# A change to a kernel

A Trainium2 kernel in Tile for eight cores. Each change is traced through the code before it is run; then its result is given, and at the end why.

## The inputs

From the reference program:

~~~python
D_MODEL = 2048
BATCH = 1
SEQ = 256
DEPTH = 1
N_MIXERS = 4
N_META = 16
D_FF = 5632
DEEPNORM_ALPHA = (2 * DEPTH) ** 0.25
DEEPNORM_BETA = (8 * DEPTH) ** -0.25
LN_EPS = 1e-5
RWKV_HEAD_DIM = 64
RWKV_HEADS = D_MODEL // RWKV_HEAD_DIM
RWKV_DECAY_LORA = max(32, int(round(1.8 * D_MODEL ** 0.5 / 32)) * 32)
RWKV_AAA_LORA = max(32, int(round(1.8 * D_MODEL ** 0.5 / 32)) * 32)
RWKV_GATE_LORA = max(32, int(round(0.6 * D_MODEL ** 0.8 / 32)) * 32)
RWKV_GN_EPS = 64e-5
RG_BLOCKS = 16
D_RNN = ((4 * D_MODEL // 3) // (RG_BLOCKS * 8)) * RG_BLOCKS * 8
RG_BLOCK_DIM = D_RNN // RG_BLOCKS
RG_C = 8.0
CONV_W = 4
FOX_HEAD_DIM = 128
FOX_HEADS = D_MODEL // FOX_HEAD_DIM
FOX_BLOCK = 128
ML_HEADS = 8
ML_QK = D_MODEL // 2
ML_V = D_MODEL
ML_DQK = ML_QK // ML_HEADS
ML_DV = ML_V // ML_HEADS
ML_CHUNK = 64
ML_EPS = 1e-6
kernel_name = 'hybrid_interleaved_rwkv7_rglru_fox_mlstm'
~~~

The reference program's inputs, by name, type and shape, before any split over the cores:

~~~text
x: bfloat16 [1, 256, 2048]
meta_tokens: bfloat16 [16, 2048]
ln_g: bfloat16 [1, 3, 2048]
ln_b: bfloat16 [1, 3, 2048]
ffn_in: bfloat16 [1, 2, 2048, 11264]
ffn_out: bfloat16 [1, 2, 5632, 2048]
rwkv_mix: bfloat16 [6, 2048]
rwkv_w_rkv: bfloat16 [3, 2048, 2048]
rwkv_w0: bfloat16 [2048]
rwkv_w1: bfloat16 [2048, 96]
rwkv_w2: bfloat16 [96, 2048]
rwkv_a0: bfloat16 [2048]
rwkv_a1: bfloat16 [2048, 96]
rwkv_a2: bfloat16 [96, 2048]
rwkv_g1: bfloat16 [2048, 256]
rwkv_g2: bfloat16 [256, 2048]
rwkv_k_k: bfloat16 [2048]
rwkv_k_a: bfloat16 [2048]
rwkv_r_k: bfloat16 [32, 64]
rwkv_gn_g: bfloat16 [2048]
rwkv_gn_b: bfloat16 [2048]
rwkv_w_o: bfloat16 [2048, 2048]
rg_w_in: bfloat16 [2048, 5376]
rg_conv_w: bfloat16 [4, 2688]
rg_conv_b: bfloat16 [2688]
rg_w_a: bfloat16 [16, 168, 168]
rg_b_a: bfloat16 [2688]
rg_w_x: bfloat16 [16, 168, 168]
rg_b_x: bfloat16 [2688]
rg_lambda: bfloat16 [2688]
rg_w_o: bfloat16 [2688, 2048]
fox_w_in: bfloat16 [2048, 6160]
fox_b_f: bfloat16 [16]
fox_w_o: bfloat16 [2048, 2048]
ml_w_in: bfloat16 [2048, 6160]
ml_b_if: bfloat16 [2, 8]
ml_norm_g: bfloat16 [2048]
ml_w_o: bfloat16 [2048, 2048]
~~~

## The kernel

This version passes the check below. Parts that the changes do not touch are left out, as marked.

~~~python
import numpy as np
import ml_dtypes
import concourse.bass as bass
import concourse.tile as tile
from concourse import mybir
BF = mybir.dt.bfloat16
F32 = mybir.dt.float32
I32 = mybir.dt.int32
ACT = mybir.ActivationFunctionType
ALU = mybir.AluOpType
AX = mybir.AxisListType
GRP = [list(range(8))]
ALPHA = 2.0 ** 0.25
CW = float(np.exp(-0.5) * 0.5)
A8 = ("core_a", "core_b", "hbm")
FF = 704
def input_shard_spec():
    return {
        "ffn_out": (None, None, A8, None),
        "rwkv_w_rkv": (None, None, A8),
        "rwkv_w0": (A8,),
        "rwkv_w2": (None, A8),
        "rwkv_a0": (A8,),
        "rwkv_a2": (None, A8),
        "rwkv_g2": (None, A8),
        "rwkv_k_k": (A8,),
        "rwkv_k_a": (A8,),
        "rwkv_r_k": (A8, None),
        "rwkv_gn_g": (A8,),
        "rwkv_gn_b": (A8,),
        "rwkv_w_o": (A8, None),
    }
# ... lines 33 to 58 left out
def kernel(tc, ins, outs):
# ... lines 60 to 66 left out
    with es:
        W = es.enter_context(tc.sbuf_pool(name="wts", bufs=1))
        K = es.enter_context(tc.sbuf_pool(name="keep", bufs=1))
        T = es.enter_context(tc.sbuf_pool(name="tmp", bufs=2))
        U = es.enter_context(tc.sbuf_pool(name="once", bufs=1))
        O = es.enter_context(tc.sbuf_pool(name="over", bufs=1))
        SL = es.enter_context(tc.sbuf_pool(name="slots", bufs=1))
        PS = es.enter_context(tc.psum_pool(name="ps", bufs=8))
        def psum(dt=F32):
            return PS.tile([128, 512 if dt == F32 else 1024], dt, name="ps")
        def slot(tag, shape):
            return SL.tile(shape, BF, name="slot_" + tag, tag="slot_" + tag)
        cst = K.tile([128, carr.shape[1]], BF, name="cst")
        def C(name):
            o, n = coff[name]
            return cst[:, o:o + n]
# ... lines 83 to 89 left out
        ffn_w = {}
        def load_ffn_in(f, which):
            wi = ins["ffn_in"]
            ffn_w.setdefault(f, [None, None, None])
            for w in which:
                n, off = (384, 0) if w == 0 else (320, 384)
                t = W.tile([128, 16, 2, n], BF, name="win_" + "ab"[w])
                ffn_w[f][w] = t
                step = 4 if f == 0 else 2
                for q in range(0, 16, step):
                    for g in range(2):
                        src = wi[0, f, q * 128:(q + step) * 128, bass.ds(pid_s * FF + (g * 5632 + off), n)]
                        nc.sync.dma_start(out=t[:, q:q + step, g, :], in_=src.rearrange("(c p) n -> p c n", p=128))
        def load_ffn_out(f):
            wo = O.tile([128, 11, 1024], BF, name="wout%d" % f, offset=0)
            src = ins["ffn_out"][0, f]
            wv4 = wo[:, 0:10, :].rearrange("p (q a) n -> p a q n", a=2)
            for n0, n1 in ((0, 384), (384, 768), (768, 1024)):
                for a in range(2):
                    m0, m1 = a * 1024 + n0, a * 1024 + n1
                    nc.sync.dma_start(out=wv4[:, a, :, n0:n1], in_=src[0:640, m0:m1].rearrange("(q p) n -> p q n", p=128))
                    nc.sync.dma_start(out=wo[64 * a:64 * a + 64, 10, n0:n1], in_=src[640:704, m0:m1])
            ffn_w[f][2] = wo
# ... lines 113 to 115 left out
        rows = K.tile([128, 256], BF, name="rows")
# ... lines 117 to 125 left out
        lw = K.tile([128, 16, 448], BF, name="lw")
        w1, a1, g1 = lw[:, :, 0:96], lw[:, :, 96:192], lw[:, :, 192:448]
        wrkv = [K.tile([128, 16, 256], BF, name="wrkv%d" % s) for s in range(3)]
        w2e = K.tile([97, 256], BF, name="w2e")
        a2e = K.tile([97, 256], BF, name="a2e")
        g2 = K.tile([128, 2, 256], BF, name="g2")
        gng = K.tile([128, 256], BF, name="gng")
        gnb = K.tile([128, 256], BF, name="gnb")
        q = nc.sync
        wo_ = K.tile([128, 2, 2048], BF, name="wo_")
# ... lines 136 to 138 left out
        def load_rkv(k):
            for c0 in range(0, 16, 4):
                q.dma_start(out=wrkv[k][:, c0:c0 + 4], in_=ins["rwkv_w_rkv"][k, c0 * 128:c0 * 128 + 512].rearrange("(c p) n -> p c n", p=128))
# ... lines 142 to 151 left out
        ident = C("ident")
# ... lines 153 to 167 left out
        def xpose_b():
            for c0 in range(0, 16, 4):
                pt = psum(BF)
                for i in range(4):
                    cs_ = slice((c0 + i) * 128, (c0 + i + 1) * 128)
                    nc.tensor.transpose(pt[:, i * 128:i * 128 + 128], xt[1][:, cs_], ident)
                nc.scalar.copy(h0B[:, c0:c0 + 4, :, 1:17], pt[:, 0:512].rearrange("p (c r j) -> p c r j", c=4, j=16))
        xpose_a()
        def halos_a(tA, eng):
            eng.tensor_copy(tA[:, :, 1:8, 0:1], tA[:, :, 0:7, 16:17])
            eng.tensor_copy(tA[:, :, 0:1, 0:1], tA[:, :, 7:8, 18:19])
            eng.tensor_copy(tA[:, :, 1:8, 19:20], tA[:, :, 0:7, 18:19])
            eng.memset(tA[:, :, 0:1, 19:20], 0.0)
        def halos_b(tA, tB, eng):
            eng.tensor_copy(tB[:, :, 1:8, 0:1], tB[:, :, 0:7, 16:17])
            eng.tensor_copy(tB[:, :, 0:1, 0:1], tA[:, :, 7:8, 16:17])
        pp = psum(BF)
        mixT = K.tile([128, 96], F32, name="mixT")
        parT = K.tile([128, 102], F32, name="parT")
        nc.tensor.transpose(pp[:, 0:96], rows1, ident[0:96, 0:96])
        nc.tensor.transpose(pp[:, 128:230], rows2, ident[0:102, 0:102])
        nc.vector.tensor_copy(mixT[:], pp[:, 0:96])
        nc.vector.tensor_copy(parT[:], pp[:, 128:230])
        ka2 = K.tile([128, 4], F32, name="ka2")
        nc.vector.tensor_scalar(out=ka2[:, 0:2], in0=parT[:, 98:100], scalar1=0.5, scalar2=None, op0=ALU.mult)
        nc.vector.tensor_scalar(out=ka2[:, 2:4], in0=parT[:, 98:100], scalar1=-0.5, scalar2=1.0, op0=ALU.mult, op1=ALU.add)
        def ffn_in(wt, groups, kouter, phases=(0, 1)):
            ntot = sum(g[1] for g in groups)
            def evac(kt, gp, up, rows, go, uo):
                th = T.tile([128, 272], F32, name="th")
                t1 = th
                gsl, usl = slice(go, go + rows), slice(uo, uo + rows)
                nc.scalar.activation(out=th[0:rows, :ntot], in_=gp[gsl, :ntot], func=ACT.Tanh, scale=0.5)
                nc.vector.scalar_tensor_tensor(out=t1[0:rows, :ntot], in0=th[0:rows, :ntot], scalar=1.0, in1=gp[gsl, :ntot], op0=ALU.add, op1=ALU.mult)
                o = 0
                for (rf, n, of) in groups:
                    dst = of(kt, slice(0, rows))
                    a, b = t1[0:rows, o:o + n], up[usl, o:o + n]
                    if len(dst.shape) == 3:
                        a = a.rearrange("p (r j) -> p r j", r=8)
                        b = b.rearrange("p (r j) -> p r j", r=8)
                    nc.vector.tensor_tensor(out=dst, in0=a, in1=b, op=ALU.mult)
                    if rows == 64:
                        dst = of(kt, slice(64, 128))
                        nc.vector.tensor_tensor(out=dst, in0=a, in1=b, op=ALU.mult)
                    o += n
            def mm(ps, lhsT, c):
                o = 0
                for (rf, n, of) in groups:
                    if isinstance(lhsT, list):
                        for i, l in enumerate(lhsT):
                            nc.tensor.matmul(ps[64 * i:64 * i + 64, o:o + n], lhsT=l, rhs=rf(c), start=(c == 0 and o == 0), stop=(c == 15), skip_group_check=True)
                    else:
                        nc.tensor.matmul(ps[:, o:o + n], lhsT=lhsT, rhs=rf(c), start=(c == 0 and o == 0), stop=(c == 15), skip_group_check=True)
                    o += n
            tiles = []
            for m in range(3):
                tiles.append((0, m, lambda c, m=m: wt[0][:, c, 0, m * 128:(m + 1) * 128], lambda c, m=m: wt[0][:, c, 1, m * 128:(m + 1) * 128]))
            for m in range(2):
                tiles.append((1, 3 + m, lambda c, m=m: wt[1][:, c, 0, m * 128:(m + 1) * 128], lambda c, m=m: wt[1][:, c, 1, m * 128:(m + 1) * 128]))
            tiles.append((1, 5, lambda c: [wt[1][:, c, 0, 256:320], wt[1][:, c, 1, 256:320]], None))
            for ph in phases:
                tl = [t for t in tiles if t[0] == ph]
                if kouter:
                    pss = [[psum() for w in t[2:] if w is not None] for t in tl]
                    for qd in range(4):
                        for t, pl in zip(tl, pss):
                            for w, ps in zip(t[2:], pl):
                                for c in range(qd * 4, qd * 4 + 4):
                                    mm(ps, w(c), c)
                    for t, pl in zip(tl, pss):
# ... lines 239 to 242 left out
                else:
                    for t in tl:
# ... lines 245 to 255 left out
                        else:
                            evac(t[1], pl[0], pl[0], 64, 0, 64)
        def out_proj(src, ncol, ktiles, per):
            n = 8 * ncol
            for c0 in range(0, 8, per):
                nn = min(per, 8 - c0)
                pss = [psum(), psum()]
                for i in range(nn):
                    for k, (lf, rhs) in enumerate(ktiles):
                        for b in range(2):
                            c = c0 + i + 8 * b
                            nc.tensor.matmul(pss[b][:, i * n:(i + 1) * n], lhsT=lf(c), rhs=rhs(c), start=(k == 0), stop=(k == len(ktiles) - 1))
                    yield 130 * len(ktiles), 0
                for b in range(2):
                    dst = src[:, :, c0 + 8 * b:c0 + 8 * b + nn, :].rearrange("p s c j -> p c s j")
                    sv = pss[b][:, 0:nn * n].rearrange("p (c s j) -> p c s j", c=nn, s=8)
                    if b:
                        nc.vector.tensor_copy(dst, sv)
                    else:
                        nc.scalar.copy(dst, sv)
        def a2a(src, ncol, stream, tag):
            rc = slot(tag, [128, 8, 16 * ncol])
            with tc.collective(replica_groups=GRP, shared_outs=[rc[:]], sems=1, stream=stream) as cc:
                (r,) = cc.sems
                inc = cc.remote_dma_broadcast_einops(rc[:], src[:].rearrange("p s c j -> p (s c j)"), remote_sem=r, rearrange="R p (S f) -> S p R f")
                cc.wait_inc(r, inc, acquire=[rc[:]])
            return rc
        def gather(dst, src, stream):
            with tc.collective(replica_groups=GRP, shared_outs=[dst], sems=1, stream=stream) as cc:
                (r,) = cc.sems
                inc = cc.remote_dma_broadcast_einops(dst, src, remote_sem=r, repeat="R p f -> S p R f")
                cc.wait_inc(r, inc, acquire=[dst])
        lock = [0]
        def newton(x, y, p, n):
            xh = T.tile([128, 32], F32, name="nwx")
            t = T.tile([128, 32], F32, name="nwt")
            xh, t = xh[0:p, 0:n], t[0:p, 0:n]
            nc.vector.tensor_scalar(out=y.bitcast(I32), in0=x.bitcast(I32), scalar1=-0.5, scalar2=float(0x5F3759DF), op0=ALU.mult, op1=ALU.add)
            nc.vector.tensor_scalar(out=xh, in0=x, scalar1=-0.5, scalar2=None, op0=ALU.mult)
            for _ in range(2):
                nc.vector.tensor_tensor(out=t, in0=y, in1=y, op=ALU.mult)
                nc.vector.tensor_tensor(out=t, in0=t, in1=xh, op=ALU.mult)
                nc.vector.scalar_tensor_tensor(out=y, in0=t, scalar=1.5, in1=y, op0=ALU.add, op1=ALU.mult)
        def bc(ap, n):
            return ap.unsqueeze(len(ap.shape)).to_broadcast(list(ap.shape) + [n])
        def ln_own(rc, res, ncol, idt, li, hf, hb):
            while lock[0]:
                yield None
            lock[0] = 1
            w = 16 * ncol
            ps = psum()
            for r in range(8):
                nc.tensor.matmul(ps[:, 0:w], lhsT=idt, rhs=rc[:, r, :], start=(r == 0), stop=(r == 7))
            z = U.tile([128, 16, ncol], F32, name="z")
            zz = U.tile([128, 16, 2, ncol], BF, name="zz")
            nc.vector.scalar_tensor_tensor(out=z[:], in0=res, scalar=ALPHA, in1=ps[:, 0:w].rearrange("p (c j) -> p c j", c=16), op0=ALU.mult, op1=ALU.add)
            nc.scalar.activation(out=zz[:, :, 1, :], in_=z[:], func=ACT.Square)
            nc.vector.tensor_copy(zz[:, :, 0, :], z[:])
            yield 1000, 1800
            st = psum()
            for c in range(16):
                nc.tensor.matmul(st[:, 0:2 * ncol], lhsT=C("ones"), rhs=zz[:, c, :, :], start=(c == 0), stop=(c == 15))
            sm = T.tile([128, 4, 32], F32, name="sm")
            m2, var, rstd = sm[:, 0, 0:ncol], sm[:, 1, 0:ncol], sm[:, 2, 0:ncol]
            nc.scalar.activation(out=m2, in_=st[:, 0:ncol], func=ACT.Square)
            nc.vector.tensor_tensor(out=z[:], in0=z[:], in1=st[:, 0:ncol].unsqueeze(1).to_broadcast([128, 16, ncol]), op=ALU.subtract)
            nc.vector.scalar_tensor_tensor(out=var, in0=st[:, ncol:2 * ncol], scalar=1e-5, in1=m2, op0=ALU.add, op1=ALU.subtract)
            newton(var, rstd, 128, ncol)
            nc.vector.tensor_tensor(out=z[:], in0=z[:], in1=bc(parT[:, li * 16:li * 16 + 16], ncol), op=ALU.mult)
            rb = rstd.unsqueeze(1).to_broadcast([128, 16, ncol])
            nc.vector.tensor_tensor(out=z[:], in0=z[:], in1=rb, op=ALU.mult)
            bb = bc(parT[:, 48 + li * 16:48 + li * 16 + 16], ncol)
            if hb is not None:
                nc.vector.tensor_tensor(out=hb, in0=z[:], in1=bb, op=ALU.add)
            if hf is not None:
                nc.gpsimd.tensor_tensor(out=hf, in0=z[:], in1=bb, op=ALU.add)
            lock[0] = 0
            yield 600, 4000
        hidA = K.tile([128, 6, 8, 20], BF, name="hidA")
        hidB = K.tile([128, 6, 8, 17], BF, name="hidB")
        resA = K.tile([128, 16, 20], BF, name="resA")
        resB = K.tile([128, 16, 17], BF, name="resB")
        pmask = K.tile([128, 8], F32, name="pmask")
        pm = K.tile([128, 1], F32, name="pm")
        def kt_list(wo, hid, n):
            flat = (lambda a: a.rearrange("p r j -> p (r j)")) if len(hid.shape) == 4 else (lambda a: a)
            l = []
            for k in range(5):
                l.append((lambda c, k=k: wo[:, 2 * k + c // 8, (c % 8) * 128:(c % 8) * 128 + 128], lambda c, k=k: flat(hid[:, k])))
            hs = lambda c: slice(64 * (c // 8), 64 * (c // 8) + 64)
            l.append((lambda c: wo[hs(c), 10, (c % 8) * 128:(c % 8) * 128 + 128], lambda c: flat(hid[hs(c), 5])))
            return l
# ... lines 348 to 360 left out
        def ffn1_b():
            yield from ffn_in(ffn_w[0], [(lambda c: h0B[:, c, :, 1:17], 128, lambda kt, rows: hidB[rows, kt, :, 1:17])], False)
            halos_b(hidA, hidB, nc.vector)
            B.src = slot("s2", [128, 8, 16, 17])
            yield from out_proj(B.src, 17, kt_list(ffn_w[0][2], hidB, 136), 3)
        Sst = K.tile([128, 2, 64], F32, name="Sst")
        otiles = {}
        otop = [0]
        def mk(name, shape, dt=BF, g=None, alias=None):
            if g is B:
                key = alias or name
                nb = (int(np.prod(shape[1:])) * (4 if dt == F32 else 2) + 31) // 32 * 32
                if key not in otiles:
                    otiles[key] = (otop[0], nb)
                    otop[0] += nb
                assert nb <= otiles[key][1]
                return O.tile(shape, dt, name="b_" + name, offset=otiles[key][0])
            if name[:2] in ("XX", "wv"):
                return T.tile(shape, dt, name=name)
            return U.tile(shape, dt, name=name)
        def level(name, shape, g, i):
            return mk(name + ("_%d" % (i % 2) if g is B and name[:2] == "XX" else ""), shape, g=g)
        wmix = [None]
        def mix_weights(k):
            if wmix[0] is None:
                wmix[0] = W.tile([128, 3, 16, 256], BF, name="win_a")
            for c in range(16):
                sc_ = mixT[:, k * 16 + c:k * 16 + c + 1]
                if c % 3 == 2:
                    nc.scalar.activation(out=wmix[0][:, k, c, :], in_=wrkv[k][:, c, :], func=ACT.Copy, scale=sc_)
                else:
                    nc.vector.tensor_scalar(out=wmix[0][:, k, c, :], in0=wrkv[k][:, c, :], scalar1=sc_, scalar2=None, op0=ALU.mult)
        def rwkv_front(g):
            g.nd = nd = g.ncol - 2 if g.name == "A" else g.ncol - 1
            n = 8 * nd
            g.n = n
            rc = a2a(g.src, g.ncol, g.name, "s3" if g is A else "s4")
            g.hf = K.tile([128, 16, g.ncol], F32, name="hf" + g.name)
            yield 0, 5000
            hb = U.tile([128, 16, g.ncol], BF, name="hb")
            yield from ln_own(rc, g.res, g.ncol, C("ident4"), 0, g.hf[:], hb[:])
            xx = U.tile([128, 16, nd], BF, name="xx")
            nc.vector.tensor_tensor(out=xx[:, :, 0:16], in0=hb[:, :, 0:16], in1=hb[:, :, 1:17], op=ALU.subtract)
            if g.name == "A":
                nc.vector.scalar_tensor_tensor(out=xx[:, :, 16:17], in0=hb[:, :, 19:20], scalar=pm[:, 0:1], in1=hb[:, :, 17:18], op0=ALU.mult, op1=ALU.subtract)
                nc.vector.tensor_tensor(out=xx[:, :, 17:18], in0=hb[:, :, 17:18], in1=hb[:, :, 18:19], op=ALU.subtract)
            hd = hb[:, :, 1:1 + nd]
            g.hg = slot("s1" if g is A else "s2", [128, 8, 16 * g.ncol])
            g.xg = slot("s3" if g is A else "s4", [128, 8, 16 * nd])
            tr = [(g.hg, hb[:]), (g.xg, xx[:])]
            with tc.collective(replica_groups=GRP, shared_outs=[d[:] for d, _ in tr], sems=2, stream=g.name) as cc:
                incs = [cc.remote_dma_broadcast_einops(d[:], v.rearrange("p c j -> p (c j)"), remote_sem=sm_, repeat="R p f -> S p R f") for sm_, (d, v) in zip(cc.sems, tr)]
                for sm_, inc, (d, _) in zip(cc.sems, incs, tr):
                    cc.wait_inc(sm_, inc, acquire=[d[:]])
            xs = U.tile([128, 3, 16, nd], BF, name="xs")
            def mix(s, eng):
                t = T.tile([128, 16, nd], BF, name="mx")
                eng.tensor_tensor(out=t[:], in0=xx[:], in1=bc(mixT[:, s * 16:s * 16 + 16], nd), op=ALU.mult)
                eng.tensor_tensor(out=xs[:, s - 3], in0=t[:], in1=hd, op=ALU.add)
            for s in (3, 4, 5):
                mix(s, nc.vector)
            if g is A:
                mix_weights(1)
            yield 0, 3000
            lp = psum()
            for s, w, m0, mm_, o in ((3, w1, 0, 96, 0), (4, a1, 0, 96, 1), (5, g1, 0, 128, 2), (5, g1, 128, 128, 3)):
                for c in range(16):
                    nc.tensor.matmul(lp[0:mm_, o * nd:(o + 1) * nd], lhsT=w[:, c, m0:m0 + mm_], rhs=xs[:, s - 3, c, :], start=(c == 0), stop=(c == 15))
                yield 500, 0
            lt = U.tile([128, 4, nd], BF, name="lt")
            nc.gpsimd.memset(lt[96:128, 0:2, :], 1.0)
            nc.scalar.activation(out=lt[0:96, 0, :], in_=lp[0:96, 0:nd], func=ACT.Tanh)
            nc.vector.tensor_copy(lt[0:96, 1, :], lp[0:96, nd:2 * nd])
            tg = T.tile([128, 2, nd], F32, name="tg%d" % nd)
            nc.scalar.activation(out=tg[:], in_=lp[:, 2 * nd:4 * nd].rearrange("p (q j) -> p q j", q=2), func=ACT.Tanh, scale=0.5)
            nc.vector.tensor_scalar(out=lt[:, 2:4, :], in0=tg[:], scalar1=0.5, scalar2=0.5, op0=ALU.mult, op1=ALU.add)
            g.LG = K.tile([128, 8, 4 * nd], BF, name="LG" + g.name)
            gather(g.LG[:], lt[:].rearrange("p c j -> p (c j)"), g.name + "L")
            if g is A:
                mix_weights(0)
                mix_weights(2)
            yield 0, 0
        def tview(g, dst, srcps):
            n = g.n
            if g.name == "A":
                sv = srcps[:, 0:2 * n].rearrange("p (h r j) -> p h r j", h=2, r=8)
                yield dst[:, :, 16:144].rearrange("p h (r j) -> p h r j", r=8), sv[:, :, :, 0:16]
                yield dst[:, :, 0:16].rearrange("p h (r j) -> p h r j", r=8), sv[:, :, :, 16:18]
            else:
                yield dst, srcps[:, 0:2 * n].rearrange("p (h t) -> p h t", h=2)
        def proj(g, s, main_only=False):
            ps = psum()
            hg = g.hg[:].rearrange("p r (c j) -> p r c j", c=16)
            xg = g.xg[:].rearrange("p r (c j) -> p r c j", c=16)
            jn = 16 if main_only else g.nd
            n = 8 * jn
            for part in range(2):
                for h in range(2):
                    for c in range(16):
                        hs = slice(h * 128, (h + 1) * 128)
                        lhsT = wmix[0][:, s, c, hs] if part else wrkv[s][:, c, hs]
                        rhs = xg[:, :, c, 0:jn] if part else hg[:, :, c, 1:1 + jn]
                        nc.tensor.matmul(ps[:, h * n:(h + 1) * n], lhsT=lhsT, rhs=rhs, start=(part + h + c == 0), stop=(part == 1 and c == 15), skip_group_check=True)
                    yield 1100, 0
            return ps
        def lora2(g, we, idx):
            ps = psum()
            nd, n = g.nd, g.n
            for h in range(2):
                nc.tensor.matmul(ps[:, h * n:(h + 1) * n], lhsT=we[0:97, h * 128:(h + 1) * 128], rhs=g.LG[0:97, :, idx * nd:(idx + 1) * nd], start=True, stop=True)
            return ps
        one = K.tile([128, 144], BF, name="one")
        nc.gpsimd.memset(one[:], 1.0)
        def rwkv_elem(g):
            n, nm = g.n, g.name
            kps = yield from proj(g, 1)
            kraw = mk("kraw", [128, 2, n])
            for d, s in tview(g, kraw[:], kps):
                nc.scalar.copy(d, s)
            if g is B:
                while not thw_free[0]:
                    yield None
            wps = lora2(g, w2e, 0)
            thw = U.tile([128, 2, n], F32, name="thw", tag="thw")
            for d, s in tview(g, thw[:], wps):
                nc.scalar.activation(out=d, in_=s, func=ACT.Tanh, scale=0.5)
            aps_ = lora2(g, a2e, 1)
            tha = mk("tha", [128, 2, n])
            for d, s in tview(g, tha[:], aps_):
                nc.scalar.activation(out=d, in_=s, func=ACT.Tanh, scale=0.5)
            kx = mk("kx", [128, 2, n])
            for h in range(2):
                nc.vector.tensor_scalar(out=kx[:, h], in0=kraw[:, h], scalar1=parT[:, 96 + h:97 + h], scalar2=None, op0=ALU.mult)
            kx2 = mk("kx2", [128, 2, n])
            nc.vector.tensor_tensor(out=kx2[:], in0=kx[:], in1=kx[:], op=ALU.mult)
            yield 150, 600
            nt = n // 2
            ssp = psum()
            for i in range(2):
                for h in range(2):
                    nc.tensor.matmul(ssp[0:nt, i * 4 + 2 * h:i * 4 + 2 * h + 2], lhsT=kx2[:, h, i * nt:(i + 1) * nt], rhs=C("bo"), start=True, stop=True)
            sst = mk("sst", [128, 16], F32)
            rs = mk("rs", [128, 8])
            nc.vector.tensor_scalar(out=sst[0:nt, 0:8], in0=ssp[0:nt, 0:8], scalar1=1e-12, scalar2=None, op0=ALU.add)
            newton(sst[0:nt, 0:8], sst[0:nt, 8:16], nt, 8)
            rsx = mk("rsx", [128, 8, 64])
# ... lines 507 to 534 left out
            for d, s in tview(g, g.vT[:], vps):
                nc.scalar.copy(d, s)
            yield 0, 0
            gp = psum()
            nd = g.nd
            lgm = mk("lgm", [128, 2, 128])
            nc.gpsimd.tensor_copy(lgm[:].rearrange("p q (r j) -> p q r j", r=8), g.LG[:].rearrange("p r (q j) -> p q r j", q=4)[:, 2:4, :, 0:16])
            for q_ in range(2):
                nc.tensor.matmul(gp[:, 0:256], lhsT=lgm[:, q_, :], rhs=g2[:, q_, :], start=(q_ == 0), stop=(q_ == 1))
            g.gate = mk("gate" + nm, [128, 256])
            nc.scalar.copy(g.gate[:], gp[:, 0:256])
        sready, thw_free = [False, False], [False]
        def chunk(g, tag, off, n, first, last, needY):
            cs = g.cs
            d = mk("d1", [128, 2, n + 1], F32, g=g) if g is B else U.tile([128, 2, n + 1], F32, name="d" + tag, tag="thw" if n == 128 else "dm")
# ... lines 550 to 552 left out
            nc.scalar.activation(out=E1[:], in_=d[:], func=ACT.Exp, scale=-CW)
            nc.scalar.activation(out=E2[:], in_=d[:], func=ACT.Exp, scale=CW)
            if g is A and n == 128:
                thw_free[0] = True
            sl = slice(off, off + n)
            al = mk("al" + tag, [128, 2, n], g=g)
            be = mk("be" + tag, [128, 2, n], g=g)
# ... lines 560 to 575 left out
            XY, AK, RR = [], [], []
            def sc(ps, o, lh, rh, rows, h):
                nc.tensor.matmul(ps[0:n, o * n:(o + 1) * n], lhsT=lh[rows, h, :], rhs=rh[rows, h, :], start=True, stop=True)
# ... lines 579 to 590 left out
            XX = []
# ... lines 592 to 639 left out
            V = tm["V"]
            def px_init():
                r = []
                for par in range(2):
                    px = psum()
                    nc.tensor.matmul(px[0:n, 0:4 * n], lhsT=ident[0:n, 0:n], rhs=XX[par][0:n].rearrange("p k h t -> p (k h t)"), start=True, stop=False, skip_group_check=True)
                    r.append(px)
                return r
            pxs = px_init()
            lv, li = 2, 1
            while lv < n:
# ... lines 651 to 663 left out
                for par in range(2):
# ... lines 665 to 674 left out
                    if par:
                        nc.scalar.copy(x[0:n, 1], pv[:, 1])
                    else:
                        nc.vector.tensor_copy(x[0:n, 1], pv[:, 1])
                    XX[par] = x
                yield 500, 800
                lv *= 2
                li += 1
            if not first:
                while not sready[0 if g is A else 1]:
                    yield None
                S0 = mk("S0" + tag, [128, 2, 64], F32, g=g)
                S0b = mk("S0b" + tag, [128, 2, 64], g=g)
                nc.vector.tensor_tensor(out=S0[:], in0=Sst[:], in1=E2[:, :, 0:1].to_broadcast([128, 2, 64]), op=ALU.mult)
                nc.vector.tensor_copy(S0b[:], S0[:])
            Ub = mk("Ub" + tag, [128, 2, 2, 64], g=g)
            def ev(par, o, i_):
                if par:
                    nc.scalar.copy(o, i_)
                else:
                    nc.vector.tensor_copy(o, i_)
# ... lines 696 to 719 left out
            if not last:
                pS = psum()
                for par in range(2):
                    for h in range(2):
                        o = pS[64 * par:64 * par + 64, h * 64:(h + 1) * 64]
                        nc.tensor.matmul(o, lhsT=tm["bt"][0:n, 2 * h + par, :], rhs=Ub[0:n, par, h, :], start=True, stop=False)
                        nc.tensor.matmul(o, lhsT=tm["ktk"][0:n, 2 * h + par, :], rhs=V[0:n, 2 * h + par, :], start=False, stop=True)
                pSv = pS[:, 0:128].rearrange("p (h v) -> p h v", h=2)
                gout = E1[:, :, n:n + 1].to_broadcast([128, 2, 64])
                if first:
                    nc.vector.tensor_tensor(out=Sst[:], in0=pSv, in1=gout, op=ALU.mult)
                else:
                    nc.vector.tensor_tensor(out=S0[:], in0=S0[:], in1=pSv, op=ALU.add)
                    nc.vector.tensor_tensor(out=Sst[:], in0=S0[:], in1=gout, op=ALU.mult)
                sready[0 if first else 1] = True
            yield 300, 500
            if not needY:
                return
            gg = mk("gg" + tag, [128, 4, 64], g=g)
            vb = mk("vb" + tag, [128, 4, 64], g=g)
            fl = lambda a: a.rearrange("p h v -> p (h v)")
            nc.gpsimd.tensor_tensor(out=fl(gg[:]), in0=gng[:], in1=g.gate[:], op=ALU.mult)
            nc.gpsimd.tensor_tensor(out=vb[:], in0=V[:], in1=bc(bon[:], 64), op=ALU.mult)
            nc.gpsimd.tensor_tensor(out=fl(vb[:]), in0=fl(vb[:]), in1=gnb[:], op=ALU.add)
            nc.gpsimd.tensor_tensor(out=fl(vb[:]), in0=fl(vb[:]), in1=g.gate[:], op=ALU.mult)
            yt = mk("yt" + tag, [128, 4, 64], F32, g=g, alias="d1")
# ... lines 746 to 774 left out
            yo = mk("yo" + tag, [128, 256], g=g)
            nc.vector.tensor_tensor(out=yo[:], in0=fl(yt[:]), in1=fl(vb[:]), op=ALU.add)
            tp = psum(BF)
            for h in range(2):
                nc.tensor.transpose(tp[:, h * 128:(h + 1) * 128], yo[:, h * 128:(h + 1) * 128], ident)
            yield 200, 800
            g.yT = K.tile([128, 2, 128], BF, name="yT" + g.name)
            nc.scalar.copy(g.yT[:], tp[:, 0:256].rearrange("p (h t) -> p h t", h=2))
        h3 = K.tile([128, 16, 32], BF, name="h3")
        def mixer_out(g):
            s2 = slot("s1" if g is A else "s2", [128, 8, 16, 16])
            yield from out_proj(s2, 16, [(lambda c, k=k: wo_[:, k, c * 128:(c + 1) * 128], lambda c, k=k: g.yT[:, k, :]) for k in range(2)], 4)
            rc = a2a(s2, 16, g.name, "s3" if g is A else "s4")
            g.h2f = K.tile([128, 16, 16], F32, name="h2f" + g.name)
            h2b = U.tile([128, 16, 16], BF, name="h2b")
            yield 0, 5000
            yield from ln_own(rc, g.hf[:, :, 1:17], 16, C("ident"), 1, g.h2f[:], h2b[:])
            g.h2 = slot("s1" if g is A else "s2", [128, 8, 256])
            gather(g.h2[:], h2b[:].rearrange("p c j -> p (c j)"), g.name)
            yield 0, 3500
        def ffn2_in(g):
            g.hid2 = K.tile([128, 6, 128], BF, name="hid" + g.name)
            h2v = g.h2[:].rearrange("p r (c j) -> p r c j", c=16)
            yield from ffn_in(ffn_w[1], [(lambda c: h2v[:, :, c, :], 128, lambda kt, rows: g.hid2[rows, kt, :])], False, (1, 0))
        def ffn2_out(g, o):
            s3 = slot("s3" if g is A else "s4", [128, 8, 16, 16])
            yield from out_proj(s3, 16, kt_list(ffn_w[1][2], g.hid2, 128), 4)
            rc = a2a(s3, 16, g.name, "s1" if g is A else "s2")
            yield 0, 5000
            yield from ln_own(rc, g.h2f[:], 16, C("ident4"), 2, None, h3[:, :, o:o + 16])
        A, B = Grp(), Grp()
        A.name, A.ncol, A.res = "A", 20, resA[:]
        B.name, B.ncol, B.res = "B", 17, resB[:]
        st8 = {}
        def wait(flag):
            while flag not in st8:
                yield None
        def chain_a():
            yield from rwkv_front(A)
            yield from rwkv_elem(A)
            yield from chunk(A, "m", 0, 16, True, False, False)
            yield from chunk(A, "1", 16, 128, False, False, True)
            yield from mixer_out(A)
            yield from wait("win_a2")
            yield from ffn2_in(A)
            yield from wait("wout2")
            yield from ffn2_out(A, 0)
        def chain_b():
            prio[1] = 2
            yield from ffn1_b()
            prio[1] = 0
            load_ffn_in(1, (1,))
            nc.sync.dma_start(out=wo_[:], in_=ins["rwkv_w_o"].rearrange("(c p) n -> p c n", p=128))
            yield from rwkv_front(B)
            yield from rwkv_elem(B)
            load_ffn_in(1, (0,))
            st8["win_a2"] = True
            yield from chunk(B, "1", 0, 128, False, True, True)
            load_ffn_out(1)
            st8["wout2"] = True
            yield from mixer_out(B)
            yield from ffn2_in(B)
            yield from ffn2_out(B, 16)
        prio = [1, 2]
        def weave(gens):
            vt = [0.0] * len(gens)
            live = list(range(len(gens)))
            pe = 0.0
            while live:
                order = sorted(live, key=lambda i: (max(vt[i], pe), prio[i]))
                for i in order:
                    try:
                        r = next(gens[i])
                    except StopIteration:
                        live.remove(i)
                        break
                    if r is None:
                        continue
                    t = max(vt[i], pe)
                    pe = t + r[0]
                    vt[i] = pe + r[1]
                    break
                else:
                    raise RuntimeError("all chains wait")
        for _ in ffn1_a():
            pass
        ET = mybir.EngineType
        with tc.manual_schedule(engines={ET.PE, ET.Activation, ET.DVE, ET.Pool}):
            weave([chain_a(), chain_b()])
        tp = psum(BF)
        for c in range(16):
            qd, cc_ = c // 4, c % 4
            nc.tensor.transpose(tp[32 * qd:32 * qd + 32, cc_ * 128:(cc_ + 1) * 128], h3[:, c, :], ident)
        ob = K.tile([128, 512], BF, name="ob")
        nc.scalar.copy(ob[:], tp[:, 0:512])
        og = W.tile([128, 8, 512], BF, name="win_a")
        gather(og[:], ob[:], "O")
        o2 = outs[0].rearrange("b s d -> (b s) d")
        for qd in range(4):
            for gi in range(2):
                eng = nc.sync if gi == 0 else nc.scalar
                p0 = 32 * qd + 16 * gi
                dst = o2[128 * gi:128 * gi + 128, qd * 512:(qd + 1) * 512].rearrange("(r t) d -> t r d", t=16)
                eng.dma_start(out=dst, in_=og[p0:p0 + 16, :, :])
~~~

## The check

Each version is built for the chip and then run in the instruction-level simulator with its race detector on. The run must end, and the outputs must be finite and agree with the reference within bounds. A version can fail by a data race, a semaphore race, a deadlock, NaN or inf, wrong values, a read of memory that it has not written, or a refusal by the build. The simulator fills memory that was never written with NaN and refuses most reads of bytes that still belong to an earlier tile. Tile gives a tile its slot at its first write; tiles of one tag take their slots in the order in which the code first writes them, while other ready work may be reordered; a deadlock over slots is found when the kernel is built. The race detector takes semaphore waits and drains, with what follows from them, as order. Queue order serves between TensorE's matmuls and transposes, except in the row-tile case below; on another engine it does not order a compute instruction's write after an earlier compute instruction's read, whatever the distance. It also counts as data races, when nothing orders them, two engines on one PSUM bank and 32-partition quadrant, reads included; two matmuls from different row tiles of one tiling mode into one bank and quadrant; and two Pool instructions in which different Q7 cores both read or both write the same 16 partitions, the cores being counted from each operand's start partition. A wait on an engine's compute instruction covers its earlier compute instructions. Most reads of SBUF or PSUM bytes last written under another tensor's name are refused, padding included.

## Change 1, to the kernel above

~~~diff
--- before.py
+++ after.py
@@ -14,6 +14,7 @@
 CW = float(np.exp(-0.5) * 0.5)
 A8 = ("core_a", "core_b", "hbm")
 FF = 704
+ORDER = ""
 def input_shard_spec():
     return {
         "ffn_out": (None, None, A8, None),
@@ -191,6 +192,10 @@
         ka2 = K.tile([128, 4], F32, name="ka2")
         nc.vector.tensor_scalar(out=ka2[:, 0:2], in0=parT[:, 98:100], scalar1=0.5, scalar2=None, op0=ALU.mult)
         nc.vector.tensor_scalar(out=ka2[:, 2:4], in0=parT[:, 98:100], scalar1=-0.5, scalar2=1.0, op0=ALU.mult, op1=ALU.add)
+        st8 = {}
+        def wait(flag):
+            while flag not in st8:
+                yield flag
         def ffn_in(wt, groups, kouter, phases=(0, 1)):
             ntot = sum(g[1] for g in groups)
             def evac(kt, gp, up, rows, go, uo):
@@ -228,6 +233,8 @@
             tiles.append((1, 5, lambda c: [wt[1][:, c, 0, 256:320], wt[1][:, c, 1, 256:320]], None))
             for ph in phases:
                 tl = [t for t in tiles if t[0] == ph]
+                if wt is ffn_w[0] and not kouter and ph == 1:
+                    st8["ffn1b_a"] = True
                 if kouter:
                     pss = [[psum() for w in t[2:] if w is not None] for t in tl]
                     for qd in range(4):
@@ -285,29 +292,25 @@
                 (r,) = cc.sems
                 inc = cc.remote_dma_broadcast_einops(dst, src, remote_sem=r, repeat="R p f -> S p R f")
                 cc.wait_inc(r, inc, acquire=[dst])
-        lock = [0]
         def newton(x, y, p, n):
-            xh = T.tile([128, 32], F32, name="nwx")
             t = T.tile([128, 32], F32, name="nwt")
-            xh, t = xh[0:p, 0:n], t[0:p, 0:n]
+            u = T.tile([128, 32], F32, name="nwu")
+            t, u = t[0:p, 0:n], u[0:p, 0:n]
             nc.vector.tensor_scalar(out=y.bitcast(I32), in0=x.bitcast(I32), scalar1=-0.5, scalar2=float(0x5F3759DF), op0=ALU.mult, op1=ALU.add)
-            nc.vector.tensor_scalar(out=xh, in0=x, scalar1=-0.5, scalar2=None, op0=ALU.mult)
-            for _ in range(2):
-                nc.vector.tensor_tensor(out=t, in0=y, in1=y, op=ALU.mult)
-                nc.vector.tensor_tensor(out=t, in0=t, in1=xh, op=ALU.mult)
-                nc.vector.scalar_tensor_tensor(out=y, in0=t, scalar=1.5, in1=y, op0=ALU.add, op1=ALU.mult)
+            nc.vector.tensor_tensor(out=t, in0=y, in1=y, op=ALU.mult)
+            nc.vector.tensor_tensor(out=t, in0=t, in1=x, op=ALU.mult)
+            nc.vector.tensor_scalar(out=u, in0=t, scalar1=0.375, scalar2=-1.25, op0=ALU.mult, op1=ALU.add)
+            nc.vector.tensor_tensor(out=u, in0=u, in1=t, op=ALU.mult)
+            nc.vector.scalar_tensor_tensor(out=y, in0=u, scalar=1.875, in1=y, op0=ALU.add, op1=ALU.mult)
         def bc(ap, n):
             return ap.unsqueeze(len(ap.shape)).to_broadcast(list(ap.shape) + [n])
-        def ln_own(rc, res, ncol, idt, li, hf, hb):
-            while lock[0]:
-                yield None
-            lock[0] = 1
+        def ln_own(gn, rc, res, ncol, idt, li, hf, hb):
             w = 16 * ncol
             ps = psum()
             for r in range(8):
                 nc.tensor.matmul(ps[:, 0:w], lhsT=idt, rhs=rc[:, r, :], start=(r == 0), stop=(r == 7))
-            z = U.tile([128, 16, ncol], F32, name="z")
-            zz = U.tile([128, 16, 2, ncol], BF, name="zz")
+            z = U.tile([128, 16, ncol], F32, name="z" + gn)
+            zz = U.tile([128, 16, 2, ncol], BF, name="zz" + gn)
             nc.vector.scalar_tensor_tensor(out=z[:], in0=res, scalar=ALPHA, in1=ps[:, 0:w].rearrange("p (c j) -> p c j", c=16), op0=ALU.mult, op1=ALU.add)
             nc.scalar.activation(out=zz[:, :, 1, :], in_=z[:], func=ACT.Square)
             nc.vector.tensor_copy(zz[:, :, 0, :], z[:])
@@ -320,7 +323,9 @@
             nc.scalar.activation(out=m2, in_=st[:, 0:ncol], func=ACT.Square)
             nc.vector.tensor_tensor(out=z[:], in0=z[:], in1=st[:, 0:ncol].unsqueeze(1).to_broadcast([128, 16, ncol]), op=ALU.subtract)
             nc.vector.scalar_tensor_tensor(out=var, in0=st[:, ncol:2 * ncol], scalar=1e-5, in1=m2, op0=ALU.add, op1=ALU.subtract)
+            yield 300, 800
             newton(var, rstd, 128, ncol)
+            yield 0, 1500
             nc.vector.tensor_tensor(out=z[:], in0=z[:], in1=bc(parT[:, li * 16:li * 16 + 16], ncol), op=ALU.mult)
             rb = rstd.unsqueeze(1).to_broadcast([128, 16, ncol])
             nc.vector.tensor_tensor(out=z[:], in0=z[:], in1=rb, op=ALU.mult)
@@ -329,7 +334,6 @@
                 nc.vector.tensor_tensor(out=hb, in0=z[:], in1=bb, op=ALU.add)
             if hf is not None:
                 nc.gpsimd.tensor_tensor(out=hf, in0=z[:], in1=bb, op=ALU.add)
-            lock[0] = 0
             yield 600, 4000
         hidA = K.tile([128, 6, 8, 20], BF, name="hidA")
         hidB = K.tile([128, 6, 8, 17], BF, name="hidB")
@@ -390,6 +394,9 @@
                     nc.scalar.activation(out=wmix[0][:, k, c, :], in_=wrkv[k][:, c, :], func=ACT.Copy, scale=sc_)
                 else:
                     nc.vector.tensor_scalar(out=wmix[0][:, k, c, :], in0=wrkv[k][:, c, :], scalar1=sc_, scalar2=None, op0=ALU.mult)
+                if c % 3 == 2 or c == 15:
+                    yield 0, 450
+            st8["mix%d" % k] = True
         def rwkv_front(g):
             g.nd = nd = g.ncol - 2 if g.name == "A" else g.ncol - 1
             n = 8 * nd
@@ -398,7 +405,7 @@
             g.hf = K.tile([128, 16, g.ncol], F32, name="hf" + g.name)
             yield 0, 5000
             hb = U.tile([128, 16, g.ncol], BF, name="hb")
-            yield from ln_own(rc, g.res, g.ncol, C("ident4"), 0, g.hf[:], hb[:])
+            yield from ln_own(g.name, rc, g.res, g.ncol, C("ident4"), 0, g.hf[:], hb[:])
             xx = U.tile([128, 16, nd], BF, name="xx")
             nc.vector.tensor_tensor(out=xx[:, :, 0:16], in0=hb[:, :, 0:16], in1=hb[:, :, 1:17], op=ALU.subtract)
             if g.name == "A":
@@ -419,8 +426,6 @@
                 eng.tensor_tensor(out=xs[:, s - 3], in0=t[:], in1=hd, op=ALU.add)
             for s in (3, 4, 5):
                 mix(s, nc.vector)
-            if g is A:
-                mix_weights(1)
             yield 0, 3000
             lp = psum()
             for s, w, m0, mm_, o in ((3, w1, 0, 96, 0), (4, a1, 0, 96, 1), (5, g1, 0, 128, 2), (5, g1, 128, 128, 3)):
@@ -436,9 +441,6 @@
             nc.vector.tensor_scalar(out=lt[:, 2:4, :], in0=tg[:], scalar1=0.5, scalar2=0.5, op0=ALU.mult, op1=ALU.add)
             g.LG = K.tile([128, 8, 4 * nd], BF, name="LG" + g.name)
             gather(g.LG[:], lt[:].rearrange("p c j -> p (c j)"), g.name + "L")
-            if g is A:
-                mix_weights(0)
-                mix_weights(2)
             yield 0, 0
         def tview(g, dst, srcps):
             n = g.n
@@ -455,6 +457,8 @@
             jn = 16 if main_only else g.nd
             n = 8 * jn
             for part in range(2):
+                if part:
+                    yield from wait("mix%d" % s)
                 for h in range(2):
                     for c in range(16):
                         hs = slice(h * 128, (h + 1) * 128)
@@ -475,11 +479,16 @@
             n, nm = g.n, g.name
             kps = yield from proj(g, 1)
             kraw = mk("kraw", [128, 2, n])
+            kx = mk("kx", [128, 2, n])
+            kx2 = mk("kx2", [128, 2, n])
+            for d, s in tview(g, kx[:], kps):
+                for h in range(2):
+                    nc.vector.tensor_scalar(out=d[:, h], in0=s[:, h], scalar1=parT[:, 96 + h:97 + h], scalar2=None, op0=ALU.mult)
             for d, s in tview(g, kraw[:], kps):
                 nc.scalar.copy(d, s)
-            if g is B:
-                while not thw_free[0]:
-                    yield None
+            for h in range(2):
+                nc.vector.tensor_tensor(out=kx2[:, h], in0=kx[:, h], in1=kx[:, h], op=ALU.mult)
+            yield 0, 700
             wps = lora2(g, w2e, 0)
             thw = U.tile([128, 2, n], F32, name="thw", tag="thw")
             for d, s in tview(g, thw[:], wps):
@@ -488,11 +497,6 @@
             tha = mk("tha", [128, 2, n])
             for d, s in tview(g, tha[:], aps_):
                 nc.scalar.activation(out=d, in_=s, func=ACT.Tanh, scale=0.5)
-            kx = mk("kx", [128, 2, n])
-            for h in range(2):
-                nc.vector.tensor_scalar(out=kx[:, h], in0=kraw[:, h], scalar1=parT[:, 96 + h:97 + h], scalar2=None, op0=ALU.mult)
-            kx2 = mk("kx2", [128, 2, n])
-            nc.vector.tensor_tensor(out=kx2[:], in0=kx[:], in1=kx[:], op=ALU.mult)
             yield 150, 600
             nt = n // 2
             ssp = psum()
@@ -543,7 +547,6 @@
                 nc.tensor.matmul(gp[:, 0:256], lhsT=lgm[:, q_, :], rhs=g2[:, q_, :], start=(q_ == 0), stop=(q_ == 1))
             g.gate = mk("gate" + nm, [128, 256])
             nc.scalar.copy(g.gate[:], gp[:, 0:256])
-        sready, thw_free = [False, False], [False]
         def chunk(g, tag, off, n, first, last, needY):
             cs = g.cs
             d = mk("d1", [128, 2, n + 1], F32, g=g) if g is B else U.tile([128, 2, n + 1], F32, name="d" + tag, tag="thw" if n == 128 else "dm")
@@ -553,7 +556,7 @@
             nc.scalar.activation(out=E1[:], in_=d[:], func=ACT.Exp, scale=-CW)
             nc.scalar.activation(out=E2[:], in_=d[:], func=ACT.Exp, scale=CW)
             if g is A and n == 128:
-                thw_free[0] = True
+                st8["thw_free"] = True
             sl = slice(off, off + n)
             al = mk("al" + tag, [128, 2, n], g=g)
             be = mk("be" + tag, [128, 2, n], g=g)
@@ -681,8 +684,7 @@
                 lv *= 2
                 li += 1
             if not first:
-                while not sready[0 if g is A else 1]:
-                    yield None
+                yield from wait("s0" if g is A else "s1")
                 S0 = mk("S0" + tag, [128, 2, 64], F32, g=g)
                 S0b = mk("S0b" + tag, [128, 2, 64], g=g)
                 nc.vector.tensor_tensor(out=S0[:], in0=Sst[:], in1=E2[:, :, 0:1].to_broadcast([128, 2, 64]), op=ALU.mult)
@@ -731,7 +733,7 @@
                 else:
                     nc.vector.tensor_tensor(out=S0[:], in0=S0[:], in1=pSv, op=ALU.add)
                     nc.vector.tensor_tensor(out=Sst[:], in0=S0[:], in1=gout, op=ALU.mult)
-                sready[0 if first else 1] = True
+                st8["s0" if first else "s1"] = True
             yield 300, 500
             if not needY:
                 return
@@ -780,7 +782,7 @@
             yield 200, 800
             g.yT = K.tile([128, 2, 128], BF, name="yT" + g.name)
             nc.scalar.copy(g.yT[:], tp[:, 0:256].rearrange("p (h t) -> p h t", h=2))
-        h3 = K.tile([128, 16, 32], BF, name="h3")
+        o2 = outs[0].rearrange("b s d -> (b s) d")
         def mixer_out(g):
             s2 = slot("s1" if g is A else "s2", [128, 8, 16, 16])
             yield from out_proj(s2, 16, [(lambda c, k=k: wo_[:, k, c * 128:(c + 1) * 128], lambda c, k=k: g.yT[:, k, :]) for k in range(2)], 4)
@@ -788,7 +790,7 @@
             g.h2f = K.tile([128, 16, 16], F32, name="h2f" + g.name)
             h2b = U.tile([128, 16, 16], BF, name="h2b")
             yield 0, 5000
-            yield from ln_own(rc, g.hf[:, :, 1:17], 16, C("ident"), 1, g.h2f[:], h2b[:])
+            yield from ln_own(g.name, rc, g.hf[:, :, 1:17], 16, C("ident"), 1, g.h2f[:], h2b[:])
             g.h2 = slot("s1" if g is A else "s2", [128, 8, 256])
             gather(g.h2[:], h2b[:].rearrange("p c j -> p (c j)"), g.name)
             yield 0, 3500
@@ -796,19 +798,33 @@
             g.hid2 = K.tile([128, 6, 128], BF, name="hid" + g.name)
             h2v = g.h2[:].rearrange("p r (c j) -> p r c j", c=16)
             yield from ffn_in(ffn_w[1], [(lambda c: h2v[:, :, c, :], 128, lambda kt, rows: g.hid2[rows, kt, :])], False, (1, 0))
-        def ffn2_out(g, o):
+        def ffn2_out(g):
             s3 = slot("s3" if g is A else "s4", [128, 8, 16, 16])
             yield from out_proj(s3, 16, kt_list(ffn_w[1][2], g.hid2, 128), 4)
             rc = a2a(s3, 16, g.name, "s1" if g is A else "s2")
             yield 0, 5000
-            yield from ln_own(rc, g.h2f[:], 16, C("ident4"), 2, None, h3[:, :, o:o + 16])
+            h3 = U.tile([128, 16, 16], BF, name="h3")
+            yield from ln_own(g.name, rc, g.h2f[:], 16, C("ident4"), 2, None, h3[:])
+            h3g = slot("s3" if g is A else "s4", [128, 8, 256])
+            gather(h3g[:], h3[:].rearrange("p c j -> p (c j)"), g.name)
+            yield 0, 3000
+            h3v = h3g[:].rearrange("p r (c j) -> p r c j", c=16)
+            ot = slot("s1" if g is A else "s2", [128, 2048])
+            t0 = 0 if g is A else 128
+            for q_ in range(4):
+                tp = psum(BF)
+                for c in range(4):
+                    nc.tensor.transpose(tp[:, c * 128:(c + 1) * 128], h3v[:, :, 4 * q_ + c, :], ident)
+                cs_ = slice(q_ * 512, (q_ + 1) * 512)
+                if q_ % 2:
+                    nc.vector.tensor_copy(ot[:, cs_], tp[:, 0:512])
+                else:
+                    nc.scalar.copy(ot[:, cs_], tp[:, 0:512])
+                nc.sync.dma_start(out=o2[t0:t0 + 128, cs_], in_=ot[:, cs_])
+                yield 400, 0
         A, B = Grp(), Grp()
         A.name, A.ncol, A.res = "A", 20, resA[:]
         B.name, B.ncol, B.res = "B", 17, resB[:]
-        st8 = {}
-        def wait(flag):
-            while flag not in st8:
-                yield None
         def chain_a():
             yield from rwkv_front(A)
             yield from rwkv_elem(A)
@@ -818,7 +834,11 @@
             yield from wait("win_a2")
             yield from ffn2_in(A)
             yield from wait("wout2")
-            yield from ffn2_out(A, 0)
+            yield from ffn2_out(A)
+        def chain_c():
+            yield from wait("ffn1b_a")
+            for k in (1, 0, 2):
+                yield from mix_weights(k)
         def chain_b():
             prio[1] = 2
             yield from ffn1_b()
@@ -834,9 +854,15 @@
             st8["wout2"] = True
             yield from mixer_out(B)
             yield from ffn2_in(B)
-            yield from ffn2_out(B, 16)
-        prio = [1, 2]
+            yield from ffn2_out(B)
+        prio = [1, 2, 3]
+        def step(gens, i):
+            return next(gens[i])
         def weave(gens):
+            for ch in ORDER:
+                i = "ABC".index(ch)
+                if isinstance(step(gens, i), str):
+                    raise RuntimeError("order")
             vt = [0.0] * len(gens)
             live = list(range(len(gens)))
             pe = 0.0
@@ -844,11 +870,11 @@
                 order = sorted(live, key=lambda i: (max(vt[i], pe), prio[i]))
                 for i in order:
                     try:
-                        r = next(gens[i])
+                        r = step(gens, i)
                     except StopIteration:
                         live.remove(i)
                         break
-                    if r is None:
+                    if isinstance(r, str):
                         continue
                     t = max(vt[i], pe)
                     pe = t + r[0]
@@ -860,19 +886,4 @@
             pass
         ET = mybir.EngineType
         with tc.manual_schedule(engines={ET.PE, ET.Activation, ET.DVE, ET.Pool}):
-            weave([chain_a(), chain_b()])
-        tp = psum(BF)
-        for c in range(16):
-            qd, cc_ = c // 4, c % 4
-            nc.tensor.transpose(tp[32 * qd:32 * qd + 32, cc_ * 128:(cc_ + 1) * 128], h3[:, c, :], ident)
-        ob = K.tile([128, 512], BF, name="ob")
-        nc.scalar.copy(ob[:], tp[:, 0:512])
-        og = W.tile([128, 8, 512], BF, name="win_a")
-        gather(og[:], ob[:], "O")
-        o2 = outs[0].rearrange("b s d -> (b s) d")
-        for qd in range(4):
-            for gi in range(2):
-                eng = nc.sync if gi == 0 else nc.scalar
-                p0 = 32 * qd + 16 * gi
-                dst = o2[128 * gi:128 * gi + 128, qd * 512:(qd + 1) * 512].rearrange("(r t) d -> t r d", t=16)
-                eng.dma_start(out=dst, in_=og[p0:p0 + 16, :, :])
+            weave([chain_a(), chain_b(), chain_c()])
~~~

### Trace

**Step 1. The diff, in order.**
- `ORDER = ""` is added; `weave` loops over it before the main loop.
- `st8` and `wait` move above `ffn_in`. `wait` now yields the flag name.
- `ffn_in` sets `st8["ffn1b_a"]` at phase 1.
- `newton` becomes one third-order step with tiles `nwt` and `nwu`; `nwx` goes.
- `ln_own` loses `lock`, gets tiles `zA`/`zB` and `zzA`/`zzB`, and two more yields.
- `mix_weights` becomes a generator, run by the new `chain_c`, and sets `mix0..2`. `proj` waits for them.
- `rwkv_elem` takes `kx` directly from PSUM, and the `thw_free` wait of B goes.
- `sready` becomes the flags `s0`/`s1`; `thw_free` becomes a flag in `st8`.
- The output goes per chain: `h3` in U, `h3g` and `ot` in slots, four transposes per bank, DMAs from SP.

**Step 2. Flags and the weave.** `ORDER` is empty, so its loop runs zero times. A waiting chain yields a string, and `if isinstance(r, str): continue` tries the next one, as `None` did. `s0` is set in A's chunk "m" (`first`) and awaited in A's chunk "1", which sets `s1` for B's chunk. No cycle appears there. `chain_c` waits for `ffn1b_a`, set by `ffn1_b` through `wt is ffn_w[0] and not kouter and ph == 1`; that call passes `ffn_w[0]` and `False`. `ffn1_a` is left out, so its `kouter` is not visible and no conclusion is drawn from it.

**Step 3. `wmix` under tag `win_a`.** Does `chain_c` write while FFN 1 still has readers to be issued? Phase 0 uses `wt[0]` and phase 1 `wt[1]`, so in B's call the flag follows all phase 0 matmuls. The new tile is first written by `mix_weights(1)`, at c = 0 on DVE; c = 2, 5, 8, 11, 14 go to ACT. `proj(g, 1)` runs part 0 from `wrkv[1]`, then stops at `wait("mix1")`, set after c = 15. So every byte of `wmix[:, 1]` is written in code order before its matmul; s = 0 and 2 likewise.

**Step 4. Newton.** With t = x·y², u = (0.375t − 1.25)·t and y·(u + 1.875) give y·(1.875 − 1.25t + 0.375t²), the next-order inverse square root step. A seed about 3.4 % off gives t − 1 near 0.07, and the remaining error, about 5/16 of its cube, is near 1e-4. `t`, `u`, `x` and `y` are separate regions. Wrong values do not come from here.

**Step 5. `ln_own` without the lock.** `z` and `zz` now have a name per chain. `st` is fully read (`m2`, `z`, `var`) before the new yield. `sm` spans yields with two buffers, and each chain holds one. The extra tiles cost 1088 + 1088 + 512 bytes, against the removed `h3` and `ob` at 1024 each: +640 bytes. The total cannot be formed from the printed lines.

**Step 6. `kx` from PSUM.** For A, `tview` yields [128, 2, 8, 16] and [128, 2, 8, 2] pairs; `d[:, h]` and `s[:, h]` agree in shape, and columns 16:144 and 0:16 cover all 144. Each DVE instruction has one PSUM tensor input, which is legal by the Trainium skill's PSUM page. ACT then reads the same bank for `kraw`; both are accesses of one tile `kps`, whose dependencies Tile orders by bank.

**Step 7. The output.** `h3v[:, :, 4 * q_ + c, :]` is [128, 8, 16], 128 columns ordered r, j, so row r·16 + j of `tp` is the token and column c·128 + p the feature. `o2[t0:t0 + 128, cs_]` matches the old mapping. `h3g` follows the `s3`/`s4` source of the a2a, and `ot` follows `rc` in `s1`/`s2`; both earlier tiles have all their accesses emitted by then. Each of these tiles is 4096 bytes per partition. Whether the builder takes a three-dimensional input for a transpose is not shown.

**Step 8. What went with the `thw_free` wait.** The tag `thw` lies in `U`, `bufs=1`. Its tiles are `thw` of A, `thw` of B, and A's `d1`: `U.tile([128, 2, n + 1], F32, name="d" + tag, tag="thw" if n == 128 else "dm")`. The removed lines held B before its `thw` until A's chunk "1" had issued the last printed reads of `d1` (`E1`, `E2`). The new code still sets `st8["thw_free"] = True`, but no printed line waits for it. A left-out, unchanged line cannot either, since the old code never set that key in `st8` and such a wait would have stuck. The order is therefore only what the weave's virtual times produce.

**Step 9. Can B's `thw` fall before A's `d1`?** After A's `thw`, A still has the rest of `rwkv_elem` and the whole chunk "m" with n = 16: levels lv = 2, 4, 8 at 500 + 800 each, plus other steps. That puts `d1` some 15 to 20 µs after A's `thw`. B finishes `ffn1_b` (out_proj alone 8 × 780), then 5000, about 10000 of `ln_own`, 3000, 4 × 500, 4 × 1100 and 700. Rough addition, with `ffn1_b` near 20 µs, puts B's `thw` near 45 to 50 µs. A's own `thw` comes near 25 to 30 µs, so its `d1` is also near 45 to 50 µs. The two meet, and `prio[1] = 0` favours B on ties.

**Step 10. What follows then.** First writes come in the order A `thw`, B `thw`, A `d1`. After B's ACT write of `thw` and `tha` comes `yield 150, 600`, and the reads of `thw` come only in left-out lines later. If the weave steps A to `d1` in that window, `d1` needs the slot that B's `thw` holds. B's reads are issued later, and `manual_schedule` keeps PE, ACT, DVE and Pool in issue order. The engine that writes `d1`, or reads it for `E1`, stands in front of B's remaining work, so neither side advances: a cycle over one slot. If A's `d1` falls wholly before or after that window, no cycle arises. The left-out costs prevent fixing the exact step.

**Step 11. Other shared U tiles.** `kraw`, `kx`, `kx2`, `tha` and `rsx` are made without `g`, so A and B share one slot each. B's `kx` can now come before A's chunk "1". If any such tile is read in A's chunk, the same kind of cycle follows; those lines are left out.

**Step 12. Weighing.** Numerics, output mapping and flags hold on the printed lines. One order that nothing enforces any more is B's `thw` against A's `d1` in a single slot, and the estimated times coincide. The likely first failure is a slot deadlock found at build time; a pass remains possible if the weave happens to keep the two apart.

Verdict before the run: it deadlocks (chance of passing: 37 in 100).

### Result

The version was refused by the build.

~~~text
AssertionError: matmul: the stationary operand (lhsT) lowers to [[2048, 128], [256, 8], [1, 16]], which must be a [K, M] pattern with exactly one free dimension (got 3 dims including the partition dim); slice or rearrange lhsT so its free dims merge (the compiler back end: "RHS AP can only have one free dimension")
~~~

## Trying a fix

The build refuses a stationary operand that has two free dimensions. The message's [2048, 128] is the partition step of `h3g`, 8 × 256 elements. Its [256, 8] and [1, 16] are r and j of `h3v[:, :, 4 * q_ + c, :]`, the input of the added transpose in `ffn2_out`. Merging them would need an r step of 16 × 1 = 16, but each sender packs (c j), so the step is 256. A repair that keeps this transpose has to place all 128 tokens of one c at a constant step. Storing `h3` as (j c) does so: the offset becomes 256r + 16j + c = 16(16r + j) + c. This is chosen over a copy before each transpose because it adds no instruction or tile. The other printed transposes take plain column slices or whole matrices.

~~~diff
--- before.py
+++ after.py
@@ -805,9 +805,9 @@
             yield 0, 5000
             h3 = U.tile([128, 16, 16], BF, name="h3")
-            yield from ln_own(g.name, rc, g.h2f[:], 16, C("ident4"), 2, None, h3[:])
+            yield from ln_own(g.name, rc, g.h2f[:], 16, C("ident4"), 2, None, h3[:].rearrange("p j c -> p c j"))
             h3g = slot("s3" if g is A else "s4", [128, 8, 256])
-            gather(h3g[:], h3[:].rearrange("p c j -> p (c j)"), g.name)
+            gather(h3g[:], h3[:].rearrange("p j c -> p (j c)"), g.name)
             yield 0, 3000
-            h3v = h3g[:].rearrange("p r (c j) -> p r c j", c=16)
+            h3v = h3g[:].rearrange("p r f -> p (r f)").rearrange("p (t c) -> p t c", c=16)
             ot = slot("s1" if g is A else "s2", [128, 2048])
             t0 = 0 if g is A else 128
@@ -815,5 +815,5 @@
                 tp = psum(BF)
                 for c in range(4):
-                    nc.tensor.transpose(tp[:, c * 128:(c + 1) * 128], h3v[:, :, 4 * q_ + c, :], ident)
+                    nc.tensor.transpose(tp[:, c * 128:(c + 1) * 128], h3v[:, :, 4 * q_ + c], ident)
                 cs_ = slice(q_ * 512, (q_ + 1) * 512)
                 if q_ % 2:
~~~

The stationary operand becomes [[2048, 128], [16, 128]], one free dimension, with token 16r + j still in output row 16r + j. `ln_own` writes the same 256 values per partition through a permuted view, and the gather stays contiguous, so no space is added. The main risk is a fault that the refusal hid: B's `thw` against A's `d1` in their single slot, since nothing waits for `thw_free`. That leaves the chance only a little above even. Chance of passing: 56 in 100.

The patched version passed the check.

The run confirms that the builder takes the operand at step 16 and that token order survives; the patched version was not run on a chip. The patch cures the fault for the check, adds no order, and gives up no overlap or part of the change; only the adjacency of h3's j goes. "whole matrices" rests for `rows1` and `rows2` on left-out definitions. The forecast slot fault did not appear, though `thw_free` is still awaited nowhere in print.

## Why change 1 failed

The Trainium skill's TensorE page gives a transpose as `in.T @ identity` and a matmul as `lhsT.T @ rhs`, so the transposed data is the stationary operand. The limit of one free dimension is taken from the message. The earlier kernel met it with `h3[:, c, :]`, 32 adjacent elements taken from a local tile.

On a chip. The build refuses this version, so no program exists and nothing reaches a chip.

The trace in hindsight. Step 7 stood at the right place. It derived the shape [128, 8, 16] and left open whether the builder takes it, yet step 12 counted the "output mapping" among what holds. The steps after slicing were never written out, nor was the data named as the stationary operand. The printed transposes before the change pass `xt[1][:, cs_]`, `yo[:, h * 128:(h + 1) * 128]` and `h3[:, c, :]`, each with one free dimension; the lines that define `rows1` and `rows2` are left out. Operands split over r, such as `hg[:, :, c, 1:1 + jn]`, appear as `rhs`. That contrast was the clue.

Steps 8 to 10 are right that no printed line waits for `thw_free` any more. The patched version does not restore that wait, and it builds and passes, so the forecast deadlock does not occur in its order. Step 9's times for both chains were estimates from costs not all printed, too loose to carry a forecast. The 640 bytes of step 5 recount correctly.

To carry over. When a change feeds a transpose or `lhsT` from a rearranged view, write out its steps and counts after slicing: outside `perf_mode=DoubleRow`, the builder takes a stationary operand only if its free dimensions merge into one, at any constant step that it accepts. A multi-dimensional view that works as `rhs` does not show that it works as `lhsT`.
